# A change to a kernel

A Trainium2 kernel in raw Bass. Each change is traced through the code before it is run; then its result is given, and at the end why.

## The inputs

From the reference program:

~~~python
D_MODEL = 2048
BATCH = 1
SEQ = 512
DEPTH = 1
CTX_LEN = 256
GRID_W = 64
W_CONV = 1024
CONV_K = 3
SSM_H = 16
SSM_P = 64
W_SSM = 1024
SSM_G = W_SSM // SSM_H
W_FFT = 1024
FFT_GROUPS = 4
FFT_GW = W_FFT // FFT_GROUPS
N_BRANCH = 3
RMS_EPS = 1e-6
U_OFF = 4 * W_CONV
IN_WIDTH = 4 * W_CONV + 2 * W_SSM + 2 * W_FFT + N_BRANCH * D_MODEL
kernel_name = "hybrid_conv_s5_fnet_parallel_dit_block"
_drawn_inputs = setup_inputs
def setup_inputs(seed: int = 0) -> dict:
    key = jax.random.key(seed)
    ks = jax.random.split(key, 26)
    f32 = jnp.float32
    nrm = lambda k, shape, std: jax.random.normal(k, shape, f32) * std
    inp = {}
    inp['x'] = nrm(ks[0], (BATCH, SEQ, D_MODEL), 1.0)
    inp['c'] = nrm(ks[1], (BATCH, D_MODEL), 1.0)
    inp['ctx'] = nrm(ks[2], (BATCH, CTX_LEN, D_MODEL), 1.0)
    inp['c_ctx'] = nrm(ks[3], (D_MODEL,), 1.0)
    inp['w_ada'] = nrm(ks[4], (DEPTH, D_MODEL, 3 * D_MODEL), 0.5 * D_MODEL ** -0.5)
    inp['b_ada'] = nrm(ks[5], (DEPTH, 3 * D_MODEL), 0.01)
    inp['g_pre'] = 1.0 + nrm(ks[6], (DEPTH, D_MODEL), 0.02)
    inp['g_post'] = 1.0 + nrm(ks[7], (DEPTH, D_MODEL), 0.02)
    inp['w_in'] = nrm(ks[8], (DEPTH, D_MODEL, IN_WIDTH), D_MODEL ** -0.5)
    inp['conv_w'] = nrm(ks[9], (DEPTH, CONV_K, W_CONV), CONV_K ** -0.5)
    inp['ssm_lam_re'] = -0.5 + nrm(ks[10], (DEPTH, 2, SSM_G, SSM_P), 0.01)
    inp['ssm_lam_im'] = (math.pi * jnp.arange(SSM_P, dtype=f32)
                         + nrm(ks[11], (DEPTH, 2, SSM_G, SSM_P), 0.01))
    inp['ssm_log_dt'] = jax.random.uniform(ks[12], (DEPTH, 2, SSM_G), f32,
                                           minval=math.log(1e-3), maxval=math.log(1e-1))
    inp['ssm_b_re'] = nrm(ks[13], (DEPTH, 2, SSM_G, SSM_P, SSM_H), (2 * SSM_H) ** -0.5)
    inp['ssm_b_im'] = nrm(ks[14], (DEPTH, 2, SSM_G, SSM_P, SSM_H), (2 * SSM_H) ** -0.5)
    inp['ssm_c_re'] = nrm(ks[15], (DEPTH, 2, SSM_G, SSM_H, SSM_P), SSM_P ** -0.5)
    inp['ssm_c_im'] = nrm(ks[16], (DEPTH, 2, SSM_G, SSM_H, SSM_P), SSM_P ** -0.5)
    inp['ssm_d'] = nrm(ks[17], (DEPTH, W_SSM), 1.0)
    inp['glu_wa'] = nrm(ks[18], (DEPTH, W_SSM, W_SSM), W_SSM ** -0.5)
    inp['glu_wb'] = nrm(ks[19], (DEPTH, W_SSM, W_SSM), W_SSM ** -0.5)
    inp['fourier_w'] = nrm(ks[20], (DEPTH, W_FFT, W_FFT), W_FFT ** -0.5)
    inp['proj_a'] = nrm(ks[21], (DEPTH, W_CONV, D_MODEL), W_CONV ** -0.5)
    inp['proj_b'] = nrm(ks[22], (DEPTH, W_SSM, D_MODEL), W_SSM ** -0.5)
    inp['proj_c'] = nrm(ks[23], (DEPTH, W_FFT, D_MODEL), W_FFT ** -0.5)
    inp['w_out'] = nrm(ks[24], (DEPTH, D_MODEL, D_MODEL), D_MODEL ** -0.5)
    return inp
def setup_inputs(seed=0):
    import zlib
    import numpy as np
    out = dict(_drawn_inputs(seed))
    spreads = {}
    factors = {'ctx': 64.0,
     'c_ctx': 64.0,
     'b_ada': 4.727,
     'g_pre': 5.057,
     'g_post': 67.201,
     'ssm_lam_re': 64.0,
     'ssm_lam_im': 37.824,
     'ssm_log_dt': 44.936,
     'ssm_b_re': 55.168,
     'ssm_b_im': 54.864,
     'ssm_c_re': 54.632,
     'ssm_c_im': 52.896,
     'ssm_d': 4.103,
     'glu_wa': 3.598,
     'glu_wb': 5.848,
     'proj_b': 3.57,
     'fourier_w': 2.997,
     'proj_c': 2.998}
    for name, (base, spread) in spreads.items():
        noise = np.random.default_rng([zlib.crc32(name.encode()), seed]).standard_normal(out[name].shape)
        drawn = base * np.exp(spread * noise) if base else spread * noise
        out[name] = __import__('jax').numpy.asarray(drawn.astype(out[name].dtype))
    for name, factor in factors.items():
        out[name] = (out[name] * factor).astype(out[name].dtype)
    return out
~~~

## The kernel

This version passes the check below. Parts that the changes do not touch are left out, as marked.

~~~python
import math
import numpy as np
import concourse.bass as bass
from concourse import mybir
F32 = mybir.dt.float32
F32R = mybir.dt.float32r
I32 = mybir.dt.int32
ALU = mybir.AluOpType
ACT = mybir.ActivationFunctionType
D = 2048
T = 512
TC = 256
GRID = 64
W = 1024
H, P, G = 16, 64, 64
FG, FGW = 4, 256
EPS = 1e-6
KD, KW = D // 128, W // 128
TT, CT = T // 128, TC // 128
# ... lines 20 to 27 left out
NSLOT = 4
TAB = 2 * (L + 1) * 2 * GB + 2 * 2 * GB * H
GC = 256
UNIT = 8
UFIRST = 8
# ... lines 33 to 41 left out
    def wait(self, n=None):
        self.eng.wait_ge(self.sem, self.n if n is None else n)
    def link(self, ins):
        self.add(ins)
        self.wait()
# ... lines 47 to 61 left out
def program(nc, x, c, ctx, c_ctx, w_ada, b_ada, g_pre, g_post, w_in, conv_w, lam_re, lam_im, log_dt,
# ... lines 63 to 69 left out
    def at(name, shape, off, dt=F32):
        n = int(np.prod(shape[1:])) * 4
        assert off + n <= top, (name, off, n, top)
        return nc.alloc_sbuf_tensor_at(name, shape, dt, offset=off)
# ... lines 74 to 82 left out
    ident = keep("ident", [128, 128])
    vecs = keep("vecs", [128, V_END])
    cs = keep("cs", [128, KD, 2])
    small = keep("small", [128, 64])
# ... lines 87 to 92 left out
    wslot = keep("wslot", [128, NSLOT, UNIT * 128])
    hx_at = keep.p
    wlo = at("wlo", [128, NSLOT, UNIT * 128], wslot_at, F32R)
# ... lines 96 to 98 left out
    whi = keep("whi", [128, 2, UNIT * 128], F32R)
    hxl_at = keep.p
    hxl = keep("hxl", [128, KD, T], F32R)
    abr_at = keep.p
# ... lines 103 to 122 left out
    S = r("S", [128, 2, 2, PB, NQ])
# ... lines 124 to 138 left out
    hch = at("hch", [128, KD, TC], abr_at, F32R)
    drow = at("drow", [G, L, H], abr_at)
    junk = at("junk", [128, D], abr_at + KD // 2 * TC * 4)
    last4 = (KD - 4) * T * 4
    ring = [at(f"ring{n}", [128, 2, 2, 512], off)
            for n, off in enumerate((hx_at + last4, hxl_at + last4, tab_at, tab_at + 8192))]
    braw = at("braw", [128, 2, P * H], tab_at)
    craw = at("craw", [128, H, 2, P], tab_at + 8192)
    htmp = at("htmp", [128, 3, T], tab_at + 16384)
# ... lines 148 to 153 left out
    hcl = r("hcl", [128, KD, TC], F32R)
    xn_at = r.p
    xn = r("xn", [128, TT, D])
    cn = r("cn", [128, CT, D])
# ... lines 158 to 164 left out
    uS = at("uS", [128, 4, TU], yo_at)
    tq = at("tq", [128, 2, NB, 4, 16], Elo_at)
    pw0, pw1 = (at(f"pw{n}", [128, 64], Elo_at + 4096 + 256 * n) for n in range(2))
# ... lines 168 to 174 left out
    bah = at("bah", [128, KW, T], abr_at, F32R)
    fT = at("fT", [128, KW * T], abr_at)
    r = Region(abr_at + KW * T * 4)
    bal_at = r.p
    bal = r("bal", [128, KW, T], F32R)
    dftt = at("dftt", [128, 2, TT, T], bal_at)
    mT_at = r.p
    mT = r("mT", [128, KD * T])
    mhi = at("mhi", [128, KD, T], mT_at, F32R)
    b2_at = r.p
    b2nd = r("b2nd", [128, KW, 2, T], F32R)
    yin = at("yin", [128, KW * T], b2_at + KW * T * 4)
    mlo = at("mlo", [128, KD, T], b2_at, F32R)
    hit = at("hit", [128, 4, T], r.p, F32R)
    gsig = r("gsig", [128, T])
    gtm1 = r("gtm1", [128, T])
    gtm2 = r("gtm2", [128, T])
    gt = r("gt", [128, T])
    dftw = r("dftw", [128, 2, FGW])
    p128 = r("p128", [128, TT, 128])
    ssq = r("ssq", [128, 16])
    ones = r("ones", [128, 128])
    pp = at("pp", [128, 2, TT, FGW], r.p)
    gwt = r("gwt", [128, 4, GC])
    gacc = r("gacc", [128, GC])
    xr = at("xr", [128, TT, D], hx_at)
    Og = at("Og", [128, TT, D], hxl_at)
    r = Region(abr_at)
    GG = r("GG", [128, D])
# ... lines 204 to 209 stand in the diff
    u_dram = nc.dram_tensor("u_dram", (128, NB * TU), F32, kind="Internal").ap()
    y_dram = nc.dram_tensor("y_dram", (128, NB * T), F32, kind="Internal").ap()
    ss = nc.alloc_psum_tensor("ss", [128, 4, 512], F32)
    ac = nc.alloc_psum_tensor("ac", [128, 4, 512], F32)
    sem = nc.alloc_semaphore
    ada_in, u_out, gw_in = ([sem(f"{name}{i}") for i in range(n)]
                            for name, n in (("ada_in", 4), ("u_out", 4), ("gw_in", 4)))
    x_in = [sem(f"x_in{i}") for i in range(TT)]
    w_in_s = [sem(f"w_in{i}") for i in range(NSLOT)]
# ... lines 219 to 224 left out
    ar_done, bb_done, var_done, rt_done, rs_done, y_done, h_ps, h_done, ac_done = map(
        sem, "ar_done bb_done var_done rt_done rs_done y_done h_ps h_done ac_done".split())
# ... lines 227 to 232 left out
    ht_done, hh_done, w_hi, w_lo, hit_done, hl_done, hs_done, b2_done, ba_done = map(
        sem, "ht_done hh_done w_hi w_lo hit_done hl_done hs_done b2_done ba_done".split())
    ml_done, o_free, gate_used, gate_out, a_done, m_done, ge_in, ge_th, gl_sig = map(
        sem, "ml_done o_free gate_used gate_out a_done m_done ge_in ge_th gl_sig".split())
    gl_done, pw_done, p_cp, p_ps, dft_in, zc_sig, gb_ps, gg_done, gp_in = map(
        sem, "gl_done pw_done p_cp p_ps dft_in zc_sig gb_ps gg_done gp_in".split())
    sq_done, o_done, xr_in, out_s, all_in = map(
        sem, "sq_done o_done xr_in out_s all_in".split())
# ... lines 241 to 243 left out
    def ph_merge(branch, mat):
        return (KD // 4, lambda i: [q for j in range(4) for q in
                                    win(COL["gl"] + branch * D, (i, 4, j)) + [(mat, 0, 0, (i, 4, j))]])
# ... lines 247 to 252 left out
    U0, A0 = [UFIRST], [4]
    ACCS = (4, 4, 8, 12, 8, 4, 8, 8)
    for (n, units), accs in zip(stream, ACCS):
        U0.append(U0[-1] + n * len(units(0)))
# ... lines 257 to 261 left out
    def unit(k, i, j):
        per = len(stream[k][1](0)) if k < 8 else 8
        return i * per + (U0[k] + j), (U0[k] + j) % NSLOT, \
            i * (per * 16 // NSLOT) + ((U0[k] + j) // NSLOT + 1) * 16
# ... lines 266 to 268 left out
    def _(sp):
        def ada_unit(n):
# ... lines 271 to 273 left out
            for h in range(2):
                sp.dma_start(ring[n % 4][:, :, h, :],
                             w_ada[r * 256:(r + 1) * 256, h * D + q * 512:h * D + (q + 1) * 512]
                             .rearrange("(k p) c -> p k c", p=128)).then_inc(ada_in[n % 4], 16)
        def first_unit(u):
            if u >= NSLOT:
                sp.wait_ge(w_used, u - (NSLOT - 1))
            sp.dma_start(wslot[:, u % NSLOT, :].rearrange("p (k c) -> p k c", k=2),
                         w_in[u * 256:(u + 1) * 256, COL["u"]:COL["u"] + 512]
                         .rearrange("(k p) c -> p k c", p=128)).then_inc(w_in_s[u % NSLOT], 16)
        for t in range(TT):
# ... lines 285 to 303 left out
        def gate_loads(br, i, j):
            if j == 0 and (br or not isinstance(i, int)):
# ... lines 306 to 308 left out
                sp.wait_ge(gate_used, i * KD + br * 4 * KD)
# ... lines 310 to 315 left out
            for r in range(4 * j, 4 * j + 4):
                if not isinstance(i, int):
                    sp.compute_val((i * GC + (2 * D + br * 4 * GC)) * 4)
                if br or not isinstance(i, int) or r > 3:
                    sp.wait_ge(gate_used, i * KD + (br * 4 * KD + r - 3))
# ... lines 321 to 352 left out
        def late_unit(j):
# ... lines 354 to 357 left out
            sp.dma_start(wslot[:, u % NSLOT, :].rearrange("p (k c) -> p k c", k=UNIT),
                         mat[row:row + 1024, cc:cc + 128].rearrange("(k p) c -> p k c", p=128))\
                .then_inc(w_in_s[u % NSLOT], 16)
# ... lines 361 to 363 left out
        for n, A in enumerate((Ar, Ai)):
# ... lines 365 to 381 left out
        for k, (turns, units) in list(enumerate(stream))[1:]:
            per = len(units(0))
            def body(i):
                for j, (mat, row, col, (ii, m, jj)) in enumerate(units(i)):
                    u = i * per + (U0[k] + j)
                    s = (U0[k] + j) % NSLOT
# ... lines 388 to 393 left out
                    sp.dma_start(wslot[:, s, :].rearrange("p (k c) -> p k c", k=UNIT),
                                 mat[row:row + 1024, bass.ds(cc, 128)]
                                 .rearrange("(k p) c -> p k c", p=128)).then_inc(w_in_s[s], 16)
# ... lines 397 to 407 left out
                    if k == 5 and j == 2 and isinstance(i, int):
                        sp.wait_ge(gate_used, D // GC * KD)
                        sp.dma_start(gate_dram[:, D - GC:D], gacc[:, :]).then_inc(gate_out, 16)
# ... lines 411 to 419 left out
            if k == 5:
                sp.wait_ge(fw_out, 32 * FG)
                sp.wait_ge(w_used, U0[5])
                sp.dma_start(dftw[:, :, :], dft_w.rearrange("(k p) c -> p k c", p=128)).then_inc(dft_in, 16)
                sp.dma_start(dftt[:, :, :, :], dft_t.rearrange("a (k p) c -> p a k c", p=128)).then_inc(dft_in, 16)
        for cb in range(4):
            for j in range(8):
                u = U0[-1] + cb * 8 + j
                sp.wait_ge(w_used, u - (NSLOT - 1))
                sp.dma_start(wslot[:, u % NSLOT, :].rearrange("p (k c) -> p k c", k=2),
                             w_out[j * 256:(j + 1) * 256, cb * 512:(cb + 1) * 512]
                             .rearrange("(k p) c -> p k c", p=128)).then_inc(w_in_s[u % NSLOT], 16)
                if cb == 0 and j == 3:
                    sp.wait_ge(w_used, U0[-1])
                    sp.wait_ge(gate_out, 16 * (D // GC))
                    sp.dma_start(gpart[:, :], gate_dram[:, :]).then_inc(gp_in, 16)
                    sp.dma_start(ball[:, :], b_ada[0:1, 2 * D:3 * D].to_broadcast([128, D])).then_inc(all_in, 16)
                    sp.dma_start(gall[:, :], g_post[0:1, :].to_broadcast([128, D])).then_inc(all_in, 16)
# ... lines 438 to 448 stand in the diff
        g = nc.gpsimd
        st.link(g.memset(ident[:, :], 0.0))
        g.affine_select(out=ident[:, :], in_=ident[:, :], compare_op=ALU.not_equal, fill=1.0, base=0,
                        pattern=[[-1, 128]], channel_multiplier=1).then_inc(id_done, 1)
        def lo(k, i, j):
            u, s, _ = unit(k, i, j)
            pool.wait_ge(w_hi, u + 1)
            g.tensor_tensor(wlo[:, s, :], wslot[:, s, :], whi[:, (U0[k] + j) % 2, :].bitcast(F32), ALU.subtract)\
                .then_inc(w_lo, 1)
        pool.wait_ge(w_lo, UFIRST)
        for j in range(10):
            lo(0, 0, j)
    @blk.tensor
    def _(pe):
        mm, tr = nc.tensor.matmul, nc.tensor.transpose
        pe.wait_ge(id_done, 1)
        pe.wait_ge(vec_in, 96)
        tr(ss[:, 0, 0:V_END], vrow[:, :], ident[0:V_END, 0:V_END])
        tr(ss[:, 1, 0:G], drow[:, :, :].rearrange("n l h -> n (l h)"), ident[0:G, 0:G]).then_inc(vec_ps, 1)
        pe.wait_ge(cs_done, 1)
        def ada(n):
# ... lines 470 to 473 left out
            for kk in range(2):
                for h in range(2):
                    p = 64 * kk + 32 * h
                    last = mm(ss[p:p + 2, 2, :], cs[:, 2 * r + kk, :], ring[n % 4][:, kk, h, :],
                              start=(r == 0), stop=(r == 7))
            last.then_inc(ada_used, 1)
        def cols(q):
            pe.wait_ge(row_cp, q + 1)
            for k in range(4):
                last = mm(ss[:, 2, 4 * k:4 * k + 4], rows[:, k * 128:(k + 1) * 128],
                          sel[:, :, :].rearrange("p h s -> p (h s)"), start=True, stop=True)
            last.then_inc(col_ps, 1)
        def turn(q, n):
            if q or n:
                pe.wait_ge(ht_done, 6 * q + n)
            if n < 4:
                pe.wait_ge(y_done, TT)
                k = 4 * q + n
                for t in range(TT):
                    last = tr(ss[:, 3, t * 128:(t + 1) * 128], xn[:, t, k * 128:(k + 1) * 128], ident[:, :])
            else:
                pe.wait_ge(y_done, TT + CT)
                for kk in range(2):
                    k = 4 * q + 2 * (n - 4) + kk
                    for t in range(CT):
                        last = tr(ss[:, 3, kk * 256 + t * 128:kk * 256 + (t + 1) * 128],
                                  cn[:, t, k * 128:(k + 1) * 128], ident[:, :])
# ... lines 501 to 503 left out
        def x_piece(q, r, ms):
            k, u = 4 * q + r, 2 * q + r // 2
            pe.wait_ge(h_done, 6 * q + r + 1)
            pe.wait_ge(w_hi, u + 1)
            for m in ms:
                w = w_of(whi[:, u % 2, :], u, r, m)
                mm(ac[:, m, :], w, hxh[:, k, :], start=(k == 0), stop=False)
                mm(ac[:, m, :], w, hxl[:, k, :], start=False, stop=False)
            pe.wait_ge(w_lo, u + 1)
            for m in ms:
                last = mm(ac[:, m, :], w_of(wlo[:, u % NSLOT, :], u, r, m), hxh[:, k, :],
                          start=False, stop=(k == KD - 1))
            return last
        def c_piece(q, r):
# ... lines 518 to 520 left out
            if k == 0:
                for b in range(2):
                    mm(ss[:, b, :], zrow[0:1, :], hch[0:1, 0:2, :].rearrange("p k t -> p (k t)"), start=True, stop=False)
# ... lines 524 to 582 left out
        def product(k, i, j, nu, a, rhs, mid=None):
# ... lines 584 to 587 left out
            for v in range(nu):
                u, s, arrived = unit(k, i, j + v)
                h = (U0[k] + j + v) % 2
                pe.wait_ge(w_hi, u + 1)
# ... lines 592 to 596 left out
                pe.wait_ge(w_lo, u + 1)
# ... lines 598 to 603 left out
        def u_turn(i):
            for j in range(2):
                for a in (2 * j, 2 * j + 1):
                    pe.wait_ge(ac_free[a], i + 1)
                for v in range(2):
                    u, s, _ = unit(0, i, 2 * j + v)
                    pe.wait_ge(w_hi, u + 1)
# ... lines 611 to 618 left out
                    pe.wait_ge(w_lo, u + 1)
# ... lines 620 to 637 left out
        def conv_turn(b):
# ... lines 639 to 658 left out
            for n in range(4):
                for dq in range(4):
# ... lines 661 to 663 left out
                    last = mm(ss[32 * dq:32 * dq + H, 0, n * 128:(n + 1) * 128],
# ... lines 665 to 670 left out
            for g in range(GB):
                o = ss[0:NX, g // 4, (g % 4) * 128:(g % 4 + 1) * 128]
                mm(o, U[:, g, NC:NQ], M[:, g, :], start=True, stop=False)
                mm(o, X[:, 0, g // 2, g % 2, :], Cp[:, 0, g, H:(L + 1) * H], start=False, stop=False)
                last = mm(o, X[:, 1, g // 2, g % 2, :], Cp[:, 1, g, 0:L * H], start=False, stop=True)
# ... lines 676 to 678 left out
        def merge(k, ready):
# ... lines 680 to 685 left out
            repeat(pe, KD // 4, body)
# ... lines 687 to 703 left out
        def channels(gr):
# ... lines 705 to 707 left out
            for t in range(TT):
                for q in range(2):
                    kk = 2 * gr + q
                    last = mm(pair[:, t, :], fT[:, kk * T + t * 128:kk * T + (t + 1) * 128], dftw[:, q, :],
# ... lines 712 to 714 left out
        for gr in range(FG):
# ... lines 716 to 718 left out
            if gr == FG - 1:
                for t in range(TT):
                    last = mm(ss[:, 0, :], p128[:, t, :], dftt[:, 0, t, :], start=(t == 0), stop=(t == TT - 1))
                last.then_inc(y128_ps, 1)
            for a in range(2):
                pe.wait_ge(ac_free[a], A0[6] // 4 + gr)
                for t in range(TT):
                    last = mm(ac[:, a, :], pp[:, gr % 2, t, a * 128:(a + 1) * 128], dftt[:, a, t, :],
                              start=(t == 0), stop=(t == TT - 1))
                last.then_inc(pw_done, 1)
        def fw_turn(i):
            for j in range(4):
                product(6, i, 3 * j, 2, 2 * j, xs_of)
                if j == 0:
                    pe.wait_ge(mix_done, 1)
                product(6, i, 3 * j + 2, 1, 2 * j + 1, b2_of)
        repeat(pe, KW // 4, fw_turn)
        merge(7, (ba_done, 2 * KW))
        for cb in range(4):
# ... lines 738 to 744 stand in the diff
                if cb == 0:
                    pe.wait_ge(ml_done, 2 * j + 2)
                for t in range(TT):
                    if j == 0 and cb == 0:
# ... lines 749 to 761 stand in the diff
                if cb == 0 and j == 5:
                    pe.wait_ge(gp_in, 16)
# ... lines 764 to 769 stand in the diff
        a = nc.scalar.activation
        cp = lambda o, i, scale=1.0: nc.scalar.activation(o, i, ACT.Copy, scale=scale)
        for rr, src in ((V_C, c[0:1, :]), (V_CC, c_ctx.rearrange("(a n) -> a n", a=1)), (V_BADA, b_ada[0:1, 0:2 * D]),
                        (V_GPRE, g_pre[0:1, :]), (V_CONV, conv_w)):
            n = src.shape[0] * src.shape[1] // 128
            act.dma_start(vrow[rr:rr + n, :], src.rearrange("a (r p) -> (a r) p", p=128)).then_inc(vec_in, 16)
        act.dma_start(drow[:, :, :], ssm_d.rearrange("a (n h) -> (a n) h", h=H).unsqueeze(1).to_broadcast([G, L, H]))\
           .then_inc(vec_in, 16)
        for i, src in enumerate((lam_re, lam_im)):
# ... lines 779 to 781 left out
        a(small[:, 0:32], vecs[:, V_C:V_END], ACT.Sigmoid).then_inc(sg_done, 1)
        toks = [xn[:, t, :] for t in range(TT)] + [cn[:, t, :] for t in range(CT)]
        def rows_cp(q):
            act.wait_ge(ada_used, 8 * q + 8)
            cp(rows[:, :], ss[:, 2, :]).then_inc(row_cp, 1)
        def high(q, n):
# ... lines 788 to 790 left out
            cp(o, htmp[:, n % 3, :]).then_inc(hh_done, 1)
        def hi_first(u):
            if u >= 2:
                act.wait_ge(w_used, u - 1)
            act.wait_ge(w_in_s[u % NSLOT], 16 * (u // NSLOT + 1))
            cp(whi[:, u % 2, :], wslot[:, u % NSLOT, :]).then_inc(w_hi, 1)
        def hi(k, i, j):
            u, s, arrived = unit(k, i, j)
            act.wait_ge(w_used, u - 1)
            act.wait_ge(w_in_s[s], arrived)
            cp(whi[:, (U0[k] + j) % 2, :], wslot[:, s, :]).then_inc(w_hi, 1)
        for t in range(TT):
            act.wait_ge(x_in[t], 16)
            st.link(a(junk[:, :], toks[t], ACT.Square, accum_out=small[:, 32 + t:33 + t]))
        act.wait_ge(var_done, 1)
        a(small[:, 46:50], small[:, 40:44], ACT.Sqrt).then_inc(rt_done, 1)
        act.wait_ge(rs_done, 1)
        for t in range(TT):
            cp(toks[t], toks[t], small[:, 52 + t:53 + t]).then_inc(y_done, 1)
# ... lines 810 to 817 left out
        for t in range(TT, TT + CT):
            st.link(a(junk[:, :], toks[t], ACT.Square, accum_out=small[:, 32 + t:33 + t]))
        act.wait_ge(var_done, 2)
        a(small[:, 50:52], small[:, 44:46], ACT.Sqrt).then_inc(rt_done, 1)
        act.wait_ge(rs_done, 2)
        for t in range(TT, TT + CT):
            cp(toks[t], toks[t], small[:, 52 + t:53 + t]).then_inc(y_done, 1)
# ... lines 825 to 839 left out
        for m in range(4):
            act.wait_ge(um_ps, m + 1)
            cp(u_of(m)[:, :, NC:NQ], places(ac[:, m, :])).then_inc(ac_free[m], 1)
        hi(0, 0, 0)
        hi(0, 0, 1)
        for m in range(4):
            cp(u_of(m)[:, :, 0:NC], places(ss[:, m // 2, (m % 2) * TC:(m % 2 + 1) * TC])).then_inc(uc_free, 1)
# ... lines 847 to 852 left out
        def swapped_b():
            act.wait_ge(p0_cp, 2)
            cp(Brw2[0:64, :, :], B1[64:128, :, :], -1.0)
            cp(Brw2[64:128, :, :], B1[0:64, :, :]).then_inc(brw_done, 1)
# ... lines 857 to 866 left out
        for n in range(4):
# ... lines 868 to 878 left out
            act.wait_ge(w_used, U0[0] + 2 * n + 2)
            act.wait_ge(u_out[n], 16)
            cp(u_of(n)[:, :, 0:NC], places(ac[:, 2 * j + 1, 0:TC])).then_inc(ac_free[2 * j + 1], 1)
            act.wait_ge(ac_free[2 * j + 1], i + 2)
            cp(u_of(n)[:, :, NC:NQ], places(ac[:, 2 * j, :])).then_inc(ac_free[2 * j], 1)
# ... lines 884 to 897 left out
        def y_rows(b):
# ... lines 899 to 901 left out
            cp(yo[:, :], ss[:, 3, :]).then_inc(yb_cp, 1)
        def conv_turn(b):
# ... lines 904 to 910 left out
            act.wait_ge(w_used, b * 8 + (U0[1] + 2))
# ... lines 912 to 914 left out
            cp(xas[:, :], ac[:, 0, :]).then_inc(ac_free[0], 1)
# ... lines 916 to 958 left out
            act.wait_ge(w_used, b * 8 + (U0[1] + 8))
# ... lines 960 to 968 left out
        for n in range(KW):
            if n >= 4:
                act.wait_ge(hl_done, n - 3)
            cp(hit[:, n % 4, :], Abr[:, sl(n, T)]).then_inc(hit_done, 1)
        act.wait_ge(hl_done, KW)
        def merge(k):
            def body(i):
                for j in range(4):
                    hi(k, i, 3 * j + 2)
                    hi(k, i, 3 * j + 3)
                    act.wait_ge(w_used, i * 12 + (U0[k] + 3 * j + 2))
# ... lines 980 to 984 left out
                    hi(k, i, 3 * j + 4)
                    if k == 2 and j % 2:
                        act.wait_ge(ge_in, i * 2 + (j + 1) // 2)
                        a(gtm1[:, :], gtm1[:, :], ACT.Tanh, scale=math.sqrt(2.0 / math.pi)).then_inc(ge_th, 1)
            repeat(act, KD // 4, body, peel=1)
        merge(2)
        def glu_turn(i):
            for j in range(4):
                hi(3, i, 4 * j + 2)
                hi(3, i, 4 * j + 3)
                act.wait_ge(w_used, i * 16 + (U0[3] + 4 * j + 2))
# ... lines 996 to 998 left out
                hi(3, i, 4 * j + 4)
                hi(3, i, 4 * j + 5)
                act.wait_ge(w_used, i * 16 + (U0[3] + 4 * j + 4))
# ... lines 1002 to 1007 left out
        def f_turn(i):
            for j in range(4):
                hi(5, i, 2 * j + 2)
                hi(5, i, 2 * j + 3)
                act.wait_ge(w_used, i * 8 + (U0[5] + 2 * j + 2))
                cp(fT[:, bass.ds(i * (4 * T) + j * T, T)], ac[:, j, :]).then_inc(ac_free[j], 1)
        repeat(act, KW // 4, f_turn)
        act.wait_ge(gate_out, 16 * (D // GC))
        act.wait_ge(zeroed, 1)
        freed(act, 4, 3, 7)
        for gr in range(FG + 1):
            if gr < FG:
# ... lines 1020 to 1023 left out
                cp(pp[:, gr % 2, :, 0:128], half[:, :, 0:128])
                cp(pp[:, gr % 2, :, 129:FGW], half[:, :, 129:FGW])
                cp(p128[:, :, 32 * gr:32 * gr + 1], half[:, :, 128:129]).then_inc(p_cp, 1)
            if gr:
                act.wait_ge(pw_done, 2 * gr - 1)
                act.wait_ge(ac_free[1], A0[6] // 4 + gr - 1)
                cp(gsig[:, :], ac[:, 0, :]).then_inc(ac_free[0], 1)
        def fw_turn(i):
            for j in range(4):
                hi(6, i, 3 * j + 2)
                hi(6, i, 3 * j + 3)
                act.wait_ge(w_used, i * 12 + (U0[6] + 3 * j + 2))
                if j:
                    freed(act, 6, i, 2 * j - 2)
                elif not isinstance(i, int) or i:
                    freed(act, 6, i - 1, 6)
                a(gsig[:, :], ac[:, (2 * j) % 4, :], ACT.Sigmoid).then_inc(zc_sig, 1)
                hi(6, i, 3 * j + 4)
        act.wait_ge(ac_free[1], A0[6] // 4 + MIX)
# ... lines 1043 to 1052 stand in the diff
                if t < 3:
                    act.wait_ge(ac_done, 3 * cb + t + 1)
                else:
                    act.wait_ge(w_used, U0[-1] + 8 * cb + 8)
                if cb or t:
# ... lines 1058 to 1065 stand in the diff
        v = nc.vector
        tt, ts_, stt, cpy = v.tensor_tensor, v.tensor_scalar, v.scalar_tensor_tensor, v.tensor_copy
        link = st.link
        v.memset(ss[:, 2, :], 0.0)
        st.link(v.memset(small[:, :], 0.0))
        dve.wait_ge(vec_ps, 1)
        cpy(dtab[:, :], ss[:, 1, 0:G])
        cpy(vecs[:, :], ss[:, 0, 0:V_END]).then_inc(vec_cp, 1)
        dve.wait_ge(vec_cp, 1)
        halves = ident[:, :].rearrange("p (kk h c) -> p kk h c", kk=2, h=2)
        ts_(zrow[:, :], ident[0:1, :], 0.0, None, ALU.mult)
        tt(sel[:, :, :], halves[:, 0, :, 0:2], halves[:, 1, :, 0:2], ALU.add)
        dve.wait_ge(sg_done, 1)
        tt(cs[:, :, :].rearrange("p k two -> p two k"), vecs[:, V_C:V_END].rearrange("p (two k) -> p two k", two=2),
           small[:, 0:32].rearrange("p (two k) -> p two k", two=2), ALU.mult).then_inc(cs_done, 1)
        MAGIC = 1.5 * 2.0 ** 23
        def nearest(o, i, scale):
            link(ts_(o, i, scale, MAGIC, ALU.mult, ALU.add))
            link(ts_(o, o, MAGIC, None, ALU.subtract))
        def exp(o, i, n, rr, p, q, e):
            link(ts_(q, i, 88.0, -87.0, ALU.min, ALU.max))
            nearest(n, q, 1.0 / math.log(2.0))
            link(stt(rr, n, -0.693145751953125, q, ALU.mult, ALU.add))
            link(stt(rr, n, -1.42860682030941723e-6, rr, ALU.mult, ALU.add))
            link(ts_(p, rr, 1.0 / 5040, 1.0 / 720, ALU.mult, ALU.add))
            for cc in (1.0 / 120, 1.0 / 24, 1.0 / 6, 0.5, 1.0, 1.0):
                link(tt(p, p, rr, ALU.mult))
                link(ts_(p, p, cc, None, ALU.add))
            link(ts_(e, n, 127.0, 8388608.0, ALU.add, ALU.mult))
            link(ts_(q, i, -87.0, None, ALU.is_ge))
# ... lines 1096 to 1101 left out
        link(ts_(a0, lre, a7[:, 0:1], None, ALU.mult))
        exp(a6, a0, a1, a2, a3, a4, ei[:, :])
        def rsqrt(at, n, rt):
            dve.wait_ge(rt_done, rt)
            s40, s46, s52 = (small[:, c0 + at:c0 + at + n] for c0 in (40, 46, 52))
            link(v.reciprocal(s52, s46))
            link(tt(s46, s52, s52, ALU.mult))
            link(tt(s46, s46, s40, ALU.mult))
            link(ts_(s46, s46, -0.5, 1.5, ALU.mult, ALU.add))
            return tt(s52, s52, s46, ALU.mult)
        def token_scale(at, n, turn):
            dve.wait_ge(act_s, at + n)
            ts_(small[:, 40 + at:40 + at + n], small[:, 32 + at:32 + at + n], 1.0 / D, EPS, ALU.mult, ALU.add)\
                .then_inc(var_done, 1)
            dve.wait_ge(var_done, turn)
            rsqrt(at, n, turn).then_inc(rs_done, 1)
        token_scale(0, TT, 1)
        link(ts_(a0, lim, a7[:, 0:1], None, ALU.mult))
        nearest(a1, a0, 1.0 / math.pi)
        link(stt(a2, a1, -3.140625, a0, ALU.mult, ALU.add))
        link(stt(a2, a1, -9.67502593994140625e-4, a2, ALU.mult, ALU.add))
        link(stt(a2, a1, -1.509957990978376432e-7, a2, ALU.mult, ALU.add))
        nearest(a3, a1, 0.5)
        link(stt(a3, a3, -2.0, a1, ALU.mult, ALU.add))
        link(tt(a3, a3, a3, ALU.mult))
        link(ts_(a3, a3, -2.0, 1.0, ALU.mult, ALU.add))
        link(tt(a1, a2, a2, ALU.mult))
        fact = [1.0 / math.factorial(n) for n in range(16)]
        link(ts_(a4, a1, fact[13], -fact[11], ALU.mult, ALU.add))
        for cc in (fact[9], -fact[7], fact[5], -fact[3], 1.0):
            link(tt(a4, a4, a1, ALU.mult))
            link(ts_(a4, a4, cc, None, ALU.add))
        link(tt(a4, a4, a2, ALU.mult))
        link(tt(a4, a4, a3, ALU.mult))
        link(ts_(a5, a1, -fact[14], fact[12], ALU.mult, ALU.add))
        for cc in (-fact[10], fact[8], -fact[6], fact[4], -fact[2], 1.0):
            link(tt(a5, a5, a1, ALU.mult))
            link(ts_(a5, a5, cc, None, ALU.add))
# ... lines 1140 to 1162 left out
        for _ in range(3):
# ... lines 1164 to 1183 left out
        def modulate(q, n):
            dve.wait_ge(h_ps, 6 * q + n + 1)
            o = htmp[:, n % 3, :]
            if n < 4:
                k = 4 * q + n
                ts_(o, ss[:, 3, :], mod[:, 0, k, 0:1], mod[:, 1, k, 0:1], ALU.mult, ALU.add).then_inc(ht_done, 1)
# ... lines 1190 to 1194 left out
        def low(q, n):
# ... lines 1196 to 1200 left out
            tt(o, htmp[:, n % 3, :], h.bitcast(F32), ALU.subtract).then_inc(h_done, 1)
        def lo_first(u):
            dve.wait_ge(w_hi, u + 1)
            tt(wlo[:, u % NSLOT, :], wslot[:, u % NSLOT, :], whi[:, u % 2, :].bitcast(F32), ALU.subtract)\
                .then_inc(w_lo, 1)
# ... lines 1206 to 1267 left out
        def powers(dst, A, e0, n, rev, b, d, T1, T2, tmp):
# ... lines 1269 to 1275 left out
            w1, w2 = (q.unsqueeze(2).to_broadcast(shape) for q in (T1, T2))
            tt(o, br, w1, ALU.mult)
            return tt(tmp, bi, w2, ALU.mult), o
        def lo(k, i, j):
            u, s, _ = unit(k, i, j)
            dve.wait_ge(w_hi, u + 1)
            tt(wlo[:, s, :], wslot[:, s, :], whi[:, (U0[k] + j) % 2, :].bitcast(F32), ALU.subtract)\
                .then_inc(w_lo, 1)
# ... lines 1284 to 1329 left out
        def conv_turn(b):
# ... lines 1331 to 1351 left out
            dve.wait_ge(w_used, b * 8 + (U0[1] + 4))
# ... lines 1353 to 1414 left out
            dve.wait_ge(w_used, b * 8 + (U0[1] + 8))
# ... lines 1416 to 1428 left out
        dve.wait_ge(w_lo, U0[1] + 2)
# ... lines 1430 to 1434 left out
        for n in range(KW):
            src = Abr[:, sl(n, T)]
            dve.wait_ge(hit_done, n + 1)
            tt(bal[:, n, :], src, hit[:, n % 4, :].bitcast(F32), ALU.subtract).then_inc(hl_done, 1)
            cpy(bah[:, n, :], src).then_inc(hs_done, 1)
        def gate_tile(br, i, r):
            n = i * KD + (br * 4 * KD + r)
            dve.wait_ge(gw_in[r % 4], i * 64 + (br * 256 + r // 4 * 16 + 16))
            if r == 0:
                if br or not isinstance(i, int):
                    dve.wait_ge(gate_out, i * 16 + br * 64)
                ts_(gacc[:, :], gwt[:, 0, :], cs[:, 0, 0:1], None, ALU.mult).then_inc(gate_used, 1)
# ... lines 1447 to 1450 left out
        def split(hi, lo, src=gt[:, :]):
# ... lines 1452 to 1468 left out
        def merge(k, br):
            def body(i):
                for j in range(4):
# ... lines 1472 to 1481 left out
                    dve.wait_ge(w_used, i * 12 + (U0[k] + 3 * j + 3))
# ... lines 1483 to 1491 left out
                    if br:
                        freed(dve, k, i, 2 * j + 1)
                        tt(o if br == 1 else gt[:, :], o, gtm2[:, :], ALU.add).then_inc(m_done, 1)
                    if br == 2:
                        dve.wait_ge(m_done, i * 4 + (16 + j + 1))
                        n = bass.ds(i * 4 + j, 1)
                        split(mhi[:, n, :].rearrange("p a t -> p (a t)"),
                              mlo[:, n, :].rearrange("p a t -> p (a t)")).then_inc(ml_done, 1)
            repeat(dve, KD // 4, body, [(st, (10, 0, 4)[br])], peel=(1 if br < 2 else 0))
# ... lines 1501 to 1503 left out
        def glu_turn(i):
            for j in range(4):
                za, wa, wb = ((3 * j + q) % 4 for q in range(3))
                lo(3, i, 4 * j + 2)
                lo(3, i, 4 * j + 3)
                dve.wait_ge(gl_sig, i * 4 + (j + 1))
                tt(gtm2[:, :], ac[:, za, :], gsig[:, :], ALU.mult).then_inc(ac_free[za], 1)
                lo(3, i, 4 * j + 4)
                lo(3, i, 4 * j + 5)
                dve.wait_ge(w_used, i * 16 + (U0[3] + 4 * j + 4))
# ... lines 1514 to 1517 left out
                tt(gt[:, :], gtm1[:, :], gtm2[:, :], ALU.mult).then_inc(gl_done, 1)
# ... lines 1519 to 1524 left out
        def f_turn(i):
            for j in range(2, 10):
                lo(5, i, j)
# ... lines 1528 to 1531 left out
        dve.wait_ge(gate_out, 16 * (D // GC))
        v.memset(pp[:, :, :, 128:129].rearrange("p a t c -> p (a t) c"), 0.0).then_inc(zeroed, 1)
        for gr in range(FG):
# ... lines 1535 to 1537 left out
            tt(gtm2[:, :], gsig[:, :], ac[:, 1, :], ALU.subtract).then_inc(ac_free[1], 1)
            split(b2nd[:, 2 * gr, 0, :], b2nd[:, 2 * gr, 1, :])
            dve.wait_ge(ac_free[1], A0[6] // 4 + gr + 1)
            link(split(b2nd[:, 2 * gr + 1, 0, :], b2nd[:, 2 * gr + 1, 1, :], gtm2[:, :]))
# ... lines 1542 to 1548 left out
        def fw_turn(i):
            for j in range(4):
                zc, fw = (2 * j) % 4, (2 * j + 1) % 4
                lo(6, i, 3 * j + 2)
                lo(6, i, 3 * j + 3)
                dve.wait_ge(zc_sig, i * 4 + (j + 1))
                tt(gtm2[:, :], ac[:, zc, :], gsig[:, :], ALU.mult).then_inc(ac_free[zc], 1)
                freed(dve, 6, i, 2 * j)
                dve.wait_ge(w_used, i * 12 + (U0[6] + 3 * j + 3))
                tt(gt[:, :], ac[:, fw, :], gtm2[:, :], ALU.mult).then_inc(ac_free[fw], 1)
                lo(6, i, 3 * j + 4)
# ... lines 1560 to 1564 left out
        merge(7, 2)
        flat = ss[:, :, :].rearrange("p q c -> p (q c)")
        for j in range(2, 8):
            lo(8, 0, j)
        dve.wait_ge(gb_ps, 1)
        dve.wait_ge(all_in, 32)
        tt(GG[:, :], ball[:, :], flat, ALU.add).then_inc(gg_done, 1)
        lo(8, 0, 8)
# ... lines 1573 to 1597 stand in the diff
NAMES = ['x', 'c', 'ctx', 'c_ctx', 'w_ada', 'b_ada', 'g_pre', 'g_post', 'w_in', 'conv_w', 'ssm_lam_re',
         'ssm_lam_im', 'ssm_log_dt', 'ssm_b_re', 'ssm_b_im', 'ssm_c_re', 'ssm_c_im', 'ssm_d', 'glu_wa', 'glu_wb',
         'fourier_w', 'proj_a', 'proj_b', 'proj_c', 'w_out']
def fourier_tables():
    k = np.arange(FGW)
    w = 2 * np.pi * (np.outer(k, k) % FGW) / FGW
    dft_w = np.concatenate([np.cos(w)[:, 0:FGW // 2 + 1], np.sin(w)[:, 1:FGW // 2]], 1) / np.sqrt(FGW)
    k = np.arange(T)
# ... lines 1606 to 1608 left out
def kernel(**inputs):
# ... lines 1610 to 1619 left out
    args.append(nc.dram_tensor("out", (1, T, D), F32, kind="ExternalOutput").ap())
# ... lines 1621 to 1623 left out
~~~

## The check

Each version is built for the chip and then run in the instruction-level simulator with its race detector on. The run must end, and the outputs must be finite and agree with the reference within bounds. A version can fail by a data race, a semaphore race, a deadlock, NaN or inf, wrong values, a read of memory that it has not written, or a refusal by the build. The simulator fills memory that was never written with NaN and refuses most reads of bytes that still belong to an earlier tile.

## Change 1, to the kernel above

~~~diff
--- before.py
+++ after.py
@@ -204,6 +204,10 @@
     gpart = r("gpart", [128, D])
     gall = r("gall", [128, D])
     ball = r("ball", [128, D])
+    whx = at("whx", [128, UNIT * 128], abr_at + D * 4, F32R)
+    LATE = 5
+    PIECES = [(t, h * D // 2, (h + 1) * D // 2) for t in range(TT) for h in range(2)][:-1] \
+        + [(TT - 1, D // 2, D // 4 * 3), (TT - 1, D // 4 * 3, D)]
     gate_dram = nc.dram_tensor("gate_dram", (128, D), F32, kind="Internal").ap()
     tab_dram = nc.dram_tensor("tab_dram", (128, NB * TAB), F32, kind="Internal").ap()
     fw_dram = nc.dram_tensor("fw_dram", (W, W), F32, kind="Internal").ap()
@@ -438,11 +442,10 @@
             if cb == 1:
                 for t in range(TT):
                     sp.dma_start(xr[:, t, :], x[0, t * 128:(t + 1) * 128, :]).then_inc(xr_in, 16)
-        for n in range(2 * TT):
-            t, w = n // 2, slice(n % 2 * D // 2, (n % 2 + 1) * D // 2)
+        for n, (t, w0, w1) in enumerate(PIECES):
             sp.wait_ge(o_done, n + 1)
-            sp.dma_start(out[0, t * 128:(t + 1) * 128, w], Og[:, t, w]).then_inc(out_s, 16)
-        sp.wait_ge(out_s, 16 * 2 * TT)
+            sp.dma_start(out[0, t * 128:(t + 1) * 128, w0:w1], Og[:, t, w0:w1]).then_inc(out_s, 16)
+        sp.wait_ge(out_s, 16 * len(PIECES))
     @blk.gpsimd
     def _(pool):
         st = Count(pool, pool_s)
@@ -738,7 +741,18 @@
             acc = (ac, ss)[cb % 2]
             if cb == 1:
                 pe.wait_ge(gg_done, 1)
-            for j in range(8):
+            def part(j, t):
+                u, s, _ = unit(8, cb, j)
+                w_ = whx if cb == 3 and j == 7 else whi[:, u % 2, :]
+                for q in range(2):
+                    kk = 2 * j + q
+                    mh, ml = (m[:, kk, t * 128:(t + 1) * 128] for m in (mhi, mlo))
+                    wh, wl = w_[:, q * 512:(q + 1) * 512], wlo[:, s, q * 512:(q + 1) * 512]
+                    mm(acc[:, t, :], mh, wh, start=(kk == 0), stop=False)
+                    mm(acc[:, t, :], mh, wl, start=False, stop=False)
+                    last = mm(acc[:, t, :], ml, wh, start=False, stop=(kk == KD - 1))
+                return last
+            for j in range(LATE if cb == 3 else 8):
                 u, s, _ = unit(8, cb, j)
                 pe.wait_ge(w_hi, u + 1)
                 pe.wait_ge(w_lo, u + 1)
@@ -749,13 +763,7 @@
                         pe.wait_ge(ac_free[t], A0[8] // 4 + (MIX if t < 2 else 0))
                     if j == 0 and cb > 1:
                         pe.wait_ge(o_free, 4 * (cb - 2) + t + 1)
-                    for q in range(2):
-                        kk = 2 * j + q
-                        mh, ml = (m[:, kk, t * 128:(t + 1) * 128] for m in (mhi, mlo))
-                        wh, wl = whi[:, u % 2, q * 512:(q + 1) * 512], wlo[:, s, q * 512:(q + 1) * 512]
-                        mm(acc[:, t, :], mh, wh, start=(kk == 0), stop=False)
-                        mm(acc[:, t, :], mh, wl, start=False, stop=False)
-                        last = mm(acc[:, t, :], ml, wh, start=False, stop=(kk == KD - 1))
+                    last = part(j, t)
                     if j == 7 and t < 3:
                         last.then_inc(ac_done, 1)
                 last.then_inc(w_used, 1)
@@ -764,6 +772,13 @@
                     for q in range(4):
                         last = mm(ss[:, q, :], ones[:, :], gpart[:, q * 512:(q + 1) * 512], start=True, stop=True)
                     last.then_inc(gb_ps, 1)
+        for t in range(TT):
+            for j in range(LATE, 8):
+                if t == 0:
+                    pe.wait_ge(w_hi, U0[-1] + 24 + j + 1)
+                    pe.wait_ge(w_lo, U0[-1] + 24 + j + 1)
+                last = part(j, t)
+            last.then_inc(ac_done, 1)
     @blk.scalar
     def _(act):
         st = Count(act, act_s)
@@ -1043,10 +1058,9 @@
         repeat(act, KW // 4, fw_turn, peel=1)
         freed(act, 6, 1, 6)
         merge(7)
-        for cb in range(4):
+        for cb in range(3):
             for j in range(2, 10):
-                if cb * 8 + j < 32:
-                    hi(8, cb, j)
+                hi(8, cb, j)
             if cb == 0:
                 act.wait_ge(ml_done, KD)
             for t in range(TT):
@@ -1058,8 +1072,19 @@
                     act.wait_ge(sq_done, 4 * cb + t)
                 a(gtm2[:, :], (ac, ss)[cb % 2][:, t, :], ACT.Square, accum_out=ssq[:, 4 * t + cb:4 * t + cb + 1])\
                     .then_inc(sq_done, 1)
+        for j in range(2, 7):
+            hi(8, 3, j)
+        act.wait_ge(w_in_s[unit(8, 3, 7)[1]], unit(8, 3, 7)[2])
+        cp(whx[:, :], wslot[:, unit(8, 3, 7)[1], :]).then_inc(w_hi, 1)
+        a(small[:, 63:64], ident[:, 0:1], ACT.Sqrt)
         act.wait_ge(var_done, 3)
-        a(small[:, 46:50], small[:, 40:44], ACT.Sqrt).then_inc(rt_done, 1)
+        for t in range(TT):
+            act.wait_ge(ac_done, 9 + t + 1)
+            act.wait_ge(sq_done, 12 + t)
+            a(gtm2[:, :], ss[:, t, :], ACT.Square, accum_out=ssq[:, 4 * t + 3:4 * t + 4]).then_inc(sq_done, 1)
+            act.wait_ge(sq_done, 12 + t + 1)
+            a(small[:, 46 + t:47 + t], ssq[:, 4 * t + 3:4 * t + 4], ACT.Sqrt, scale=1.0 / D,
+              bias=small[:, 58 + t:59 + t]).then_inc(rt_done, 1)
     @blk.vector
     def _(dve):
         st = Count(dve, dve_s)
@@ -1573,25 +1598,38 @@
         dve.wait_ge(gg_done, 1)
         tt(GG[:, :], GG[:, :], gall[:, :], ALU.mult).then_inc(gg_done, 1)
         dve.wait_ge(gg_done, 2)
-        for cb in range(4):
-            for j in range(2 if cb else 9, 10 if cb < 3 else 8):
+        for cb in range(3):
+            for j in range(2 if cb else 9, 10):
                 lo(8, cb, j)
             for t in range(TT):
                 dve.wait_ge(sq_done, 4 * cb + t + 1)
                 w = slice(cb * 512, cb * 512 + 512)
                 tt(Og[:, t, w], (ac, ss)[cb % 2][:, t, :], GG[:, w], ALU.mult).then_inc(o_free, 1)
-        link(v.tensor_reduce(small[:, 40:44], ssq[:, :].rearrange("p (t c) -> p t c", t=TT),
+        link(v.tensor_reduce(small[:, 58:62], ssq[:, :].rearrange("p (t c) -> p t c", t=TT)[:, :, 0:3],
                              mybir.AxisListType.X, ALU.add))
-        ts_(small[:, 40:44], small[:, 40:44], 1.0 / D, EPS, ALU.mult, ALU.add).then_inc(var_done, 1)
+        ts_(small[:, 58:62], small[:, 58:62], 1.0 / D, EPS, ALU.mult, ALU.add).then_inc(var_done, 1)
+        for j in range(2, 7):
+            lo(8, 3, j)
+        u, s, _ = unit(8, 3, 7)
+        dve.wait_ge(w_hi, u + 1)
+        tt(wlo[:, s, :], wslot[:, s, :], whx[:, :].bitcast(F32), ALU.subtract).then_inc(w_lo, 1)
         dve.wait_ge(var_done, 3)
-        link(rsqrt(0, TT, 3))
-        dve.wait_ge(o_free, 4 * TT)
         dve.wait_ge(xr_in, 64)
         for t in range(TT):
-            for h in range(2):
-                o = Og[:, t, h * D // 2:(h + 1) * D // 2]
-                stt(o, o, small[:, 52 + t:53 + t], xr[:, t, h * D // 2:(h + 1) * D // 2], ALU.mult, ALU.add)\
-                    .then_inc(o_done, 1)
+            dve.wait_ge(ac_done, 9 + t + 1)
+            tt(Og[:, t, 1536:2048], ss[:, t, :], GG[:, 1536:2048], ALU.mult).then_inc(o_free, 1)
+            s40, s46, s52, s58 = (small[:, c0 + t:c0 + t + 1] for c0 in (40, 46, 52, 58))
+            dve.wait_ge(sq_done, 12 + t + 1)
+            link(ts_(s40, ssq[:, 4 * t + 3:4 * t + 4], 1.0 / D, s58, ALU.mult, ALU.add))
+            dve.wait_ge(rt_done, 3 + t)
+            link(v.reciprocal(s52, s46))
+            link(stt(s40, s52, s52, s40, ALU.mult, ALU.mult))
+            link(ts_(s40, s40, -0.5, 1.5, ALU.mult, ALU.add))
+            link(tt(s52, s52, s40, ALU.mult))
+            dve.wait_ge(o_free, 12 + t + 1)
+            for w0, w1 in [(a_, b_) for t_, a_, b_ in PIECES if t_ == t]:
+                o = Og[:, t, w0:w1]
+                stt(o, o, s52, xr[:, t, w0:w1], ALU.mult, ALU.add).then_inc(o_done, 1)
     block.__exit__(None, None, None)
 CONV_STEPS = 12
 TAB_STORES = 4
~~~

### Trace

1. The diff, hunk by hunk.
- Allocations: `whx` (F32R, 4096 bytes per partition) at `abr_at + D * 4`; `LATE = 5`; `PIECES` has 9 column ranges.
- SP stores: 9 DMAs gated by `o_done`; final wait `out_s >= 144`.
- PE: matmuls move into `part(j, t)`; cb = 3 runs j = 0..4 in the old loop; unit (3, 7) uses `whx`.
- PE tail: for each t, j = 5..7 into `ss[:, t, :]`, then `ac_done` +1.
- ACT: cb loop cut to 0..2; `hi(8, 3, 2..6)`; copy into `whx`; dummy Sqrt into `small[:, 63]`; per t a Square of `ss[:, t, :]` and a Sqrt into `small[:, 46+t]`.
- DVE: cb loop cut to 0..2; partial sums into `small[:, 58:62]`; `lo(8, 3, 2..6)` and a hand-written lo for unit 7; per t a multiply reading `ss[:, t, :]`, a Newton step and the output pieces.

2. `whx` aliasing. `r = Region(abr_at)` places `GG` at 0..8191 and `gpart` at 8192..16383 from `abr_at`, so `whx` (8192..12287) lies over `gpart`. Can the copy overwrite `gpart` while PE reads it? PE reads `gpart` at `cb == 0 and j == 5`. The copy follows `hi(8, 3, 6)` on ACT. With B = `U0[-1]`, that is u = B+30, and it waits `w_used >= B+29`, which PE posts at cb = 3, j = 4, long after the `gb_ps` matmuls. The Trainium skill ("TensorE: Matmul & The Clock Gate") states that matmuls start and end in program order. `gpart` is dead by then. PE reads `whx` only after `w_hi >= B+32`, posted by the copy itself.

3. `w_used` counts. cb = 0..2 post 24, cb = 3 posts 5 (j = 0..4), final value B+29; the tail posts none. Largest waits: ACT `hi(8,3,6)` needs B+29; SP for u = B+31 needs `u - 3` = B+28; ACT at cb = 2, t = 3 needs B+24. All are reachable. The `whx` copy waits only on `w_in_s` of its slot, which SP fills after B+28.

4. `whi` and `wlo` slots in the tail. Units B+29 (j = 5) and B+30 (j = 6) sit in opposite `whi` halves and stay live through all four t; unit B+31 would have taken the half of B+29 and goes to `whx`. `hi(8,3,5)` overwrites the half of unit B+27 after `w_used >= B+28`; `hi(8,3,6)` overwrites that of B+28 after B+29. `wlo` slots of B+29, B+30, B+31 are distinct mod 4. Slot of B+31 was last read for B+27; DVE writes it after `w_hi >= B+32`, which follows B+29 on ACT. The tail waits `w_hi`, `w_lo >= B+30, B+31, B+32` for j = 5, 6, 7; ACT and DVE each post up to B+32. Covered.

5. Accumulation. cb = 3 uses `ss`; `start=(kk == 0)` at j = 0, `stop` at kk = 15 in the tail. Each t owns a 512-column fp32 bank, so interleaved groups do not clear each other's bits. The closure's `acc` and `cb` remain `ss` and 3 after the loop, as the tail requires.

6. `ac_done`. cb = 0..2 post 3 each (j = 7, t < 3), total 9 on the printed lines; the tail posts 10, 11, 12, 13. The waits `9 + t + 1` match. Whether omitted lines post `ac_done` earlier is not printed; the unchanged `3 * cb + t + 1` waits start from 0, consistent with this count.

7. Deadlock test. ACT waits `var_done >= 3`; DVE posts it after its cb = 2 loop, which needs `sq_done >= 12`, posted by ACT before `hi(8,3,2)`. PE cb = 3, j = 0 needs `o_free >= 5..8` (cb = 1). `lo(8,3,2)` comes after DVE's cb = 2 evacuation, which needs only `sq_done`; ACT's cb = 2 squares need PE to finish cb = 2, needing `w_lo` up to B+24, posted by `lo(8, 2, 2..9)` earlier. `rt_done`: 2 earlier posts, then 3..6, matching `3 + t`. `o_done` reaches 2+2+2+3 = 9. No cycle.

8. `small` and `ssq`. The reduce reads columns 0:3 of each t, written by the squares up to `sq_done` 12, which DVE waited at cb = 2, t = 3. Column 3 is read by ACT after `sq_done >= 13 + t` and by DVE after the same wait. The bias `small[:, 58+t]` is read by ACT after `var_done >= 3`. `s46` is read after `rt_done`. `small[:, 63]` has no reader; its source `ident[:, 0:1]` holds 0 or 1, so the root is finite. Arithmetic: s40 = variance + eps, s52 = 1/sqrt, `s52*s52*s40`, then `-0.5x + 1.5`, as in `rsqrt`. Passing `s52` as both tensor and pointer scalar in SBUF is legal on VectorE.

9. The two readers of `ss[:, t, :]`. In the removed cb = 3 trip, DVE executed `dve.wait_ge(sq_done, 4 * cb + t + 1)` before `tt(Og[:, t, w], ... [:, t, :], GG[:, w], ALU.mult)`, so ScalarE had finished with the bank. The new lines:
- DVE: `dve.wait_ge(ac_done, 9 + t + 1)` then `tt(Og[:, t, 1536:2048], ss[:, t, :], ...)`; `dve.wait_ge(sq_done, 12 + t + 1)` comes only afterwards.
- ACT: `act.wait_ge(ac_done, 9 + t + 1)`, `act.wait_ge(sq_done, 12 + t)`, then Square of `ss[:, t, :]`.
Is anything ordering the two reads? t = 0: ACT has `var_done` 3 and `sq_done` 12 already; DVE has `var_done` 3 and `xr_in` 64. Both are released by the single increment `ac_done` = 10, and both read bank 0 of `ss` on all 128 partitions. ACT waits on no `o_free`; DVE's earlier waits cover only `sq_done` 12. t = 1: DVE has seen `sq_done` 13, the square of bank 0, not of bank 1; both start on `ac_done` = 11. t = 3: the same at 13. The Trainium skill ("PSUM — Partial Sum Buffer") states that two engines on one bank × quadrant at once raise a collision error, a ScalarE read against a VectorE read included, and that colliding readers mostly get wrong data. These reads are an unordered bank conflict on every t.

10. Remaining accesses. PE writes bank t+1 while bank t is read: different banks. `Og[:, t, 1536:2048]` is re-read after `o_free >= 13 + t`, which also covers the earlier columns. `gtm2` writes on ACT are chained by `sq_done >= 12 + t`. The pieces of t = 3 are 0:1024, 1024:1536, 1536:2048, full coverage, in the same order on SP and DVE.

11. Weighing. Counts, aliasing and arithmetic close in steps 2 to 8 and 10. The one open fault is step 9: the dropped `sq_done` wait leaves ScalarE and VectorE reading the same PSUM bank with no order, first at t = 0 on `ac_done` = 10. The simulated values alone could come out right, since both accesses are reads, so a pass is possible only if read pairs go unflagged. The expected result is a data race reported as a PSUM bank conflict.

Verdict before the run: it fails with a data race (chance of passing: 17 in 100).

### Result

The version failed with a data race.

~~~text
PsumBankConflict: PSUM bank conflict (core 0): Activation READ(ss) and the earlier DVE READ(ss) both use PSUM bank 0, partitions 0-31, and nothing orders them: the earlier instruction is DVE instruction #1580 and engine Activation is only synchronized with DVE instructions through #1579.
Prior Instruction I-10669 : DVE TensorTensor wait:S[ac_done]>=10 out=[dt.float32@Og_149_set+1536:[[8192, 128], [1, 512]]] in=[dt.float32@ss_set:[[2048, 128], [1, 512]], dt.float32@GG_150_set+1536:[[2048, 128], [1, 512]]] op=AluOpType.mult  update:S[o_free]++1
Current Instruction I-8138 : ACT Activation wait:S[sq_done]>=12 out=[dt.float32@gtm2_139_set:[[512, 128], [1, 512]], dt.float32@ssq_143_set+3:[[16, 128], [1, 1]]] in=[dt.float32@ss_set:[[2048, 128], [1, 512]], 0, 1, 0] func=ActivationFunctionType.Square  update:S[sq_done]++1
~~~

## Trying a fix

Step 9 found this fault. The DVE TensorTensor waits for `ac_done` 10 and the ACT Square for `sq_done` 12, after `ac_done` 10; both read `ss` bank 0 unordered. The repair moves the `sq_done` wait, `12 + t + 1`, before the multiply, for all four banks.

~~~diff
--- before.py
+++ after.py
@@ -1617,8 +1617,7 @@
         dve.wait_ge(xr_in, 64)
         for t in range(TT):
-            dve.wait_ge(ac_done, 9 + t + 1)
+            dve.wait_ge(sq_done, 12 + t + 1)
             tt(Og[:, t, 1536:2048], ss[:, t, :], GG[:, 1536:2048], ALU.mult).then_inc(o_free, 1)
             s40, s46, s52, s58 = (small[:, c0 + t:c0 + t + 1] for c0 in (40, 46, 52, 58))
-            dve.wait_ge(sq_done, 12 + t + 1)
             link(ts_(s40, ssq[:, 4 * t + 3:4 * t + 4], 1.0 / D, s58, ALU.mult, ALU.add))
             dve.wait_ge(rt_done, 3 + t)
~~~

The Square of bank `t` posts `sq_done` 13 + t after its own wait for `ac_done` 10 + t, so the new wait orders the multiply behind both the matmuls and the Square. ACT waits on nothing that DVE posts after `var_done` 3, so no cycle arises, and no count changes. The remaining risk is a fault hidden behind this one, such as a left-out use of `small` columns 58 to 63 or of the bytes under `whx`. Chance of passing: 88 in 100.

The patched version passed the check.

The run confirms that the reported conflict is gone and that no second fault was hidden behind it for this check; the patched version was not run on a chip. The patch cures the fault: each multiply now follows the Square of its own bank. It gives up only the overlap of those two reads, which the bank does not allow; the late tail, `whx` and the nine output pieces stay. Through PE, the `ac_done` waits of ACT do depend on the last `w_lo` posts, which DVE makes after `var_done` 3; those posts stand before DVE's last loop, so they close no cycle either.

## Why change 1 failed

The deciding rule is in the Trainium skill ("PSUM — Partial Sum Buffer"): two engines may not use one bank × quadrant at once, even when both only read. Before the change, `dve.wait_ge(sq_done, 4 * cb + t + 1)` ahead of the multiply protected this pair.

A chip would be harmed whenever the reads overlap: that page reports status 1004 and mostly wrong data for colliding readers (not run on a chip here).

The trace in hindsight. The forecast was right, and step 9 decided it. The result settles step 11's doubt: the checker flags read-against-read pairs. The message shows t = 0 only; the conflicts at later t were not run separately. Steps 3, 6 and 7 rested on counts that left-out lines could alter (`w_used`, `ac_done`, `rt_done`), step 2 on the unprinted body of `Region`, and step 8's claim that `s52` may be tensor and scalar cited no page. The patched version keeps those lines except VectorE's `ac_done` wait of step 6, and its pass bears them out for the build and simulator only.

To carry over. When a change lets ScalarE and VectorE both wait on the matmul's semaphore before reading one bank × quadrant of PSUM, check that something orders the two reads, such as a wait of one reader for the other's completion; reads by two engines that may overlap there conflict.
